# Transformer layer: latent attention, Fourier and convolution mixing, routed experts

A Trainium2 kernel in Tile, and a series of changes to it. Each change is traced through the code, then its result is given.

The kernel normalises 1024 tokens, projects them with matmuls whose operands are split into a high and a low F32R part, and builds conv, Fourier and eight attention heads' outputs in `oT`. An output projection, a router and 32 expert blocks with an overflow loop follow, and a last loop normalises the result. In the attention part TensorE runs in the order of the code under `tc.manual_schedule`, while ScalarE and VectorE evacuate PSUM, ScalarE forms exponentials, and both prepare operands together with GpSimd. Large SBUF tiles share the slots of the tags in `SLOTS` ("W" 7, "H" 16, "L" 10, "O" 8, "M" 6), and PSUM has three "acc" and two "sm" slots. Data dependences and slot releases are turned into waits automatically, so when every slot of its tag is held, a tile's first write waits until an earlier tile of its tag has had its last reader.

## The inputs

The reference program's inputs, by name, type and shape:

~~~text
x: float32 [1, 1024, 1024]
ln_in_g: float32 [1024]
ln_in_b: float32 [1024]
w_in: float32 [1, 1024, 1696]
g_q: float32 [1, 384]
g_kv: float32 [1, 256]
w_uq: float32 [1, 384, 8, 96]
w_ukv: float32 [1, 256, 8, 128]
w_conv: float32 [1, 3, 256]
w_out: float32 [1, 1024, 1024]
ln1_g: float32 [1, 1024]
ln1_b: float32 [1, 1024]
w_group: float32 [1, 1024, 4]
b_group: float32 [1, 4]
w_router: float32 [1, 1024, 4, 8]
b_router: float32 [1, 4, 8]
w_gate: float32 [1, 4, 8, 1024, 256]
w_up: float32 [1, 4, 8, 1024, 256]
w_down: float32 [1, 4, 8, 256, 1024]
ln2_g: float32 [1, 1024]
ln2_b: float32 [1, 1024]
~~~

## The kernel

This version passes the check below. Parts that the changes do not touch are left out, as marked.

~~~python
import numpy as np
from concourse import bass, mybir
F32 = mybir.dt.float32
F32R = mybir.dt.float32r
BF16 = mybir.dt.bfloat16
I32 = mybir.dt.int32
U32 = mybir.dt.uint32
AF = mybir.ActivationFunctionType
ALU = mybir.AluOpType
AX = mybir.AxisListType
PSUM = bass.MemoryType.PSUM
DRAM = bass.MemoryType.DRAM
P = 128
NTOK = 1024
D = 1024
NT = NTOK // P
KD = D // P
H = 8
QR = 384
KVR = 256
NE = 32
BLK = P
NOV = 15
EMPTY = 4096.0
ALPHA = 2.0 ** 0.25
SCALE = 96 ** -0.5
LN_EPS = 1e-5
RMS_EPS = 1e-6
RF = 4
NF = NTOK // RF
LEAD = 4
HOLD = 2
GA = 6
def constants():
# ... lines 35 to 39 left out
    c["ropec"] = np.ascontiguousarray(np.tile(np.concatenate([cos, cos], 0), (4, 1)).astype(np.float32))
    c["ropes"] = np.ascontiguousarray(np.tile(np.concatenate([-sin, sin], 0), (4, 1)).astype(np.float32))
# ... lines 42 to 69 left out
def layout(i):
# ... lines 71 to 82 left out
    def col(v):
        return v.reshape(-1, P).T
# ... lines 85 to 89 left out
    def wqt(cols):
        return cols.reshape(3, P, P).transpose(1, 0, 2).reshape(P, 3 * P)
    qt = [wqt(wq[:, 2 * hp:2 * hp + 2, :64].reshape(QR, P)) for hp in range(4)]
    qt += [wqt(wq[:, 4 * j:4 * j + 4, 64:].reshape(QR, P)) for j in range(2)]
    z["wq"] = np.stack(qt)
# ... lines 95 to 107 left out
def build(tc, nc, A, dbg=None, stop=None):
    import contextlib
    V, S, G, T = nc.vector, nc.scalar, nc.gpsimd, nc.tensor
    ctx = contextlib.ExitStack()
    cp = ctx.enter_context(tc.tile_pool(name="cp", bufs=1))
    tp = ctx.enter_context(tc.tile_pool(name="tp", bufs=1))
    sp = ctx.enter_context(tc.tile_pool(name="sp", bufs=2))
    dp = ctx.enter_context(tc.tile_pool(name="dp", bufs=1, space=DRAM))
    pp = ctx.enter_context(tc.tile_pool(name="pp", bufs=1, space=PSUM))
    SLOTS = {"W": 7, "H": 16, "L": 10, "O": 8, "M": 6}
    def dump(name, ap):
        if dbg and name in dbg:
            nc.sync.dma_start(A[name], ap)
    def f32(ap):
        return ap.bitcast(F32)
    def big(tag, name, dt=F32, shape=(P, 1024)):
        return tp.tile(list(shape), dt, name=name, tag=tag, bufs=SLOTS[tag])
    def acc(name="acc"):
        return pp.tile([P, 1024], F32, name=name, tag="acc", bufs=3)
    def sm(name="sm"):
        return pp.tile([P, 512], F32, name=name, tag="sm", bufs=2)
    def s2(name, shape=(P, 512)):
        return sp.tile(list(shape), F32, name=name, tag="s2", bufs=4)
    def qtile(name, dt=F32):
        return sp.tile([P, 512], dt, name=name, bufs=1)
    def split(src, hi, lo):
        S.activation(hi, src, AF.Copy)
        V.tensor_sub(lo, src, f32(hi))
    def mm3(out, lh, ll, rh, rl, start, stop):
        T.matmul(out, lh, rh, start=start, stop=False)
        T.matmul(out, lh, rl, start=False, stop=False)
        T.matmul(out, ll, rh, start=False, stop=stop)
    def half(i):
        return slice(512 * i, 512 * i + 512)
    def tok(t):
        return slice(t * P, (t + 1) * P)
    ident = cp.tile([P, P], F32, name="ident")
    nc.scalar.dma_start(ident, A["ident"])
    vec = cp.tile([P, 43], F32, name="vec")
# ... lines 147 to 150 left out
    eps = cp.tile([P, 2], F32, name="eps")
    V.memset(eps[:, 0:1], LN_EPS)
    V.memset(eps[:, 1:2], RMS_EPS)
    ones = cp.tile([P, P], F32, name="ones")
    V.memset(ones, 1.0)
    bd = big("L", "bd", F32, (P, 2 * P))
    negi = cp.tile([NT, NT], F32, name="negi")
    ah_d = dp.tile([NTOK, D], F32, name="ah_d")
    h1_d = dp.tile([NTOK, D], F32, name="h1_d")
    y_d = dp.tile([2 * NTOK, D], F32, name="y_d")
    def stats(src):
        st = sp.tile([P, 2, 6], F32, name="st", bufs=4)
        for j in range(2):
            V.bn_stats(st[:, j], src[:, half(j)])
        mv = sp.tile([P, 2], F32, name="mv", bufs=4)
        V.bn_aggr(mv, st)
        rs = sp.tile([P, 1], F32, name="rs", bufs=4)
        S.activation(rs, mv[:, 1:2], AF.Sqrt, bias=eps[:, 0:1])
        V.reciprocal(rs, rs)
        return mv[:, 0:1], rs
# ... lines 171 to 174 left out
    def load_w(j):
        n = 512 if j == "pe" else 1024
        raw = big("W", "wr", F32, (P, n))
        nc.sync.dma_start(raw, A["wpe"] if j == "pe" else A["wt"][j])
        wts[j] = [raw, n]
    def split_w(j):
        raw, n = wts[j]
        wh, wl = big("W", "wh", F32R, (P, n)), big("W", "wl", F32R, (P, n))
        split(raw, wh, wl)
        wts[j] = (wh, wl)
# ... lines 185 to 197 left out
    def ln_tile(t):
        mu, rs = stats(xt[t])
        if t % 2 == 0:
            V.tensor_scalar(xt[t], xt[t], mu, rs, op0=ALU.subtract, op1=ALU.mult)
        else:
            nb = sp.tile([P, 1], F32, name="nb")
            V.tensor_scalar(nb, mu, rs, -1.0, op0=ALU.mult, op1=ALU.mult)
            S.activation(xt[t], xt[t], AF.Identity, bias=nb, scale=rs)
    def scaled_residual(t):
        al = big("M", "al")
        G.tensor_tensor(al, xt[t], ag, ALU.mult)
        G.tensor_tensor(al, al, ab, ALU.add)
        nc.sync.dma_start(ah_d[tok(t)], al)
    def transp(hf_, k):
        ps = sm("tr")
        for j in range(4):
            T.transpose(ps[:, tok(j)], xt[4 * hf_ + j][:, tok(k)], ident)
        h = s2("hf")
        S.activation(h, ps, AF.Identity, bias=lnb[:, k:k + 1], scale=lng[:, k:k + 1])
        V.tensor_copy(hh[k][:, half(hf_)], h)
        V.tensor_sub(hl[k][:, half(hf_)], h, f32(hh[k][:, half(hf_)]))
    IP = {}
    def inproj_half(j, i):
        wh, wl = wts[j]
        m = 64 if j == "pe" else P
        if j not in IP:
            IP[j] = acc("ip")
        for k in range(KD):
            mm3(IP[j][:m, half(i)], wh[:, k * m:(k + 1) * m], wl[:, k * m:(k + 1) * m], hh[k][:, half(i)],
                hl[k][:, half(i)], k == 0, k == KD - 1)
    def inproj(j):
        for i in range(2):
            inproj_half(j, i)
        return IP[j]
# ... lines 232 to 244 left out
    for k in range(KD):
        transp(1, k)
    S.activation(ag, ag, AF.Copy, scale=ALPHA)
    S.activation(ab, ab, AF.Copy, scale=ALPHA)
    for t in range(NT):
        scaled_residual(t)
# ... lines 251 to 256 left out
    def fourier_in(ct, ps):
        fT = big("L", "fT")
        S.activation(fT, ps, AF.Copy)
        av = [big("L", "fa", F32, (P, 4, 256)) for _ in range(2)]
        for t in range(8):
            ps = sm("fc")
            T.matmul(ps[:, :256], fT[:, tok(t)], bd, start=True, stop=True)
            S.activation(av[t // 4][:, t % 4], ps[:, :256], AF.Copy)
        return av
    def butterfly(av):
# ... lines 267 to 274 left out
        u = [big("M", "fu", F32, (P, 2, 2, 256)) for _ in range(2)]
        us = [u[0][:, 0], u[0][:, 1], u[1][:, 0], u[1][:, 1]]
        G.tensor_tensor(us[0], p_, pp_, ALU.add)
        G.tensor_tensor(us[2], p_, pp_, ALU.subtract)
        G.tensor_tensor(us[1][:, :, 0:128], m_[:, :, 0:128], mm_[:, :, 128:256], ALU.subtract)
        G.tensor_tensor(us[1][:, :, 128:256], m_[:, :, 128:256], mm_[:, :, 0:128], ALU.add)
        G.tensor_tensor(us[3][:, :, 0:128], m_[:, :, 0:128], mm_[:, :, 128:256], ALU.add)
        G.tensor_tensor(us[3][:, :, 128:256], m_[:, :, 128:256], mm_[:, :, 0:128], ALU.subtract)
        fu.append(us)
    ft = {}
    def load_ft(k1):
        ft[k1] = big("W", "ftab", F32, (P, 2, 2, NF))
        nc.sync.dma_start(ft[k1].rearrange("p a b n -> p (a b n)"), A["ft"][k1])
    def fourier_out(k1, ct):
        if oT[6 + ct] is None:
            oT[6 + ct] = big("O", "oF")
        ov = oT[6 + ct].rearrange("p (k r) -> p r k", r=RF)
        ps = sm("fy")
        n = 0
        for be in range(2):
            for ri in range(2):
                T.matmul(ps[:, :NF], fu[ct][k1][:, be, 128 * ri:128 * ri + 128], ft[k1][:, be, ri], start=n == 0,
                         stop=n == 3)
                n += 1
        S.activation(ov[:, k1], ps[:, :NF], AF.Copy)
    fa0 = fourier_in(0, IP[5])
    inproj_half(0, 0)
# ... lines 302 to 305 left out
    class Latent:
        def __init__(self, n):
            self.n, self.cf, self.sq = n, [], None
        def add(self, ps):
            c = big("O", "cf")
            V.tensor_copy(c, ps)
            s = big("O", "sq")
            S.activation(s, ps, AF.Square)
            if self.sq is not None:
                G.tensor_tensor(s, s, self.sq, ALU.add)
            self.sq = s
            self.cf.append(c)
        def norm(self):
            self.rst = big("O", "rst")
            for i in range(2):
                ps = sm("ms")
                T.matmul(ps, ones, self.sq[:, half(i)], start=True, stop=True)
                S.activation(self.rst[:, half(i)], ps, AF.Sqrt, bias=eps[:, 1:2], scale=1.0 / self.n)
                V.reciprocal(self.rst[:, half(i)], self.rst[:, half(i)])
        def done(self):
            out = []
            for c in self.cf:
                V.tensor_mul(c, c, self.rst)
                ch, cl = big("L", "ch", F32R), big("L", "cl", F32R)
                split(c, ch, cl)
                out.append((ch, cl))
            return out
# ... lines 333 to 354 left out
    ropek = [big("O", "ropek", F32, (32, 1024)) for _ in range(2)]
    nc.sync.dma_start(ropek[0], A["ropec"][0:32])
    nc.sync.dma_start(ropek[1], A["ropes"][0:32])
    inproj("pe")
    lq.norm()
# ... lines 360 to 362 left out
    V.tensor_add(kr, kr, k2)
    S.activation(kr, kr, AF.Copy, scale=SCALE)
    krs = big("O", "krs")
    krh, krl = krs[0:32], krs[32:64]
    S.activation(krh.bitcast(F32R), kr, AF.Copy)
    V.tensor_sub(krl, kr, krh)
    split_w(7)
# ... lines 370 to 372 left out
    cvs[0] = big("O", "cs")
    S.activation(cvs[0], IP[7], AF.Copy)
    cq = lq.done()
    split_w(8)
    load_w(9)
    def conv_mid(j, ps):
        up = big("O", "up")
        V.tensor_mul(up, ps, cvs[j])
        y = big("O", "oC")
        V.tensor_scalar(y, up, wconv[:, 3 * j + 1:3 * j + 2], None, op0=ALU.mult)
        V.scalar_tensor_tensor(y[:, 1:], up[:, :NTOK - 1], wconv[:, 3 * j:3 * j + 1], y[:, 1:], op0=ALU.mult, op1=ALU.add)
        V.scalar_tensor_tensor(y[:, :NTOK - 1], up[:, 1:], wconv[:, 3 * j + 2:3 * j + 3], y[:, :NTOK - 1],
                               op0=ALU.mult, op1=ALU.add)
        oT[4 + j] = y
    inproj(8)
    conv_mid(0, IP[8])
    split_w(9)
    load_w(10)
    inproj(9)
    V.tensor_mul(oT[4], IP[9], oT[4])
    split_w(10)
    load_w(11)
    inproj(10)
    cvs[1] = big("O", "cs")
    S.activation(cvs[1], IP[10], AF.Copy)
    split_w(11)
    load_w(12)
    inproj(11)
    conv_mid(1, IP[11])
    split_w(12)
    def load_kv(name, tag):
        raw = big("W", name + "r")
        nc.sync.dma_start(raw, A[name])
        rv = raw.rearrange("p (a k c) -> p a k c", k=2, c=P if name == "wk" else 512)
        for k in range(2):
            G.tensor_scalar(rv[:, :, k], rv[:, :, k], gkv[:, k:k + 1], 0.0, op0=ALU.mult, op1=ALU.add)
        h_, l_ = big(tag, name + "h", F32R), big(tag, name + "l", F32R)
        split(raw, h_, l_)
        return h_, l_
    wvh, wvl = load_kv("wv", "W")
    wkh, wkl = load_kv("wk", "M")
    inproj(12)
    V.tensor_mul(oT[5], IP[12], oT[5])
    for n, (ch, cl) in enumerate(ckv + cq):
        dump(f"cn{n}", f32(ch))
    dump("kr", krh)
    dE = {n: big("H", n, F32R) for n in ("QE", "QEl", "KE", "KEl")}
    sets = []
    for s in range(2):
        d = {n: big("H", f"{n}{s}", F32R) for n in ("QO", "QOl", "KO", "KOl")}
        d.update(dE)
        sets.append(d)
    vv = [big("H", "v", F32, (P, 2, 512)) for _ in range(4)]
    def const_rows(d, e, zero, one, pe, eng=None):
        eng = eng or G
        for n in ("K" + e, "K" + e + "l", "Q" + e + "l"):
            eng.memset(f32(d[n][zero]), 0.0)
        eng.memset(f32(d["K" + e][one]), 1.0)
        V.tensor_copy(d["K" + e][pe], krh)
        V.tensor_copy(d["K" + e + "l"][pe], krl)
    def qw(j):
        raw = qtile("wqr")[:, :3 * P]
        nc.sync.dma_start(raw, A["wq"][j])
        for k in range(3):
            G.tensor_scalar(raw[:, tok(k)], raw[:, tok(k)], gq[:, k:k + 1], 0.0, op0=ALU.mult, op1=ALU.add)
        wh, wl = qtile("wqh", F32R)[:, :3 * P], qtile("wql", F32R)[:, :3 * P]
        split(raw, wh, wl)
        return wh, wl
    def qproj(w):
        ps = acc("qp")
        for i in range(2):
            for k in range(3):
                mm3(ps[:, half(i)], w[0][:, tok(k)], w[1][:, tok(k)], cq[k][0][:, half(i)], cq[k][1][:, half(i)],
                    k == 0, k == 2)
        return ps
    def qnope(hp, ps):
        d = sets[hp % 2]
        S.activation(d["QE"][0:64], ps[0:64], AF.Copy)
        V.tensor_sub(d["QEl"][0:64], ps[0:64], f32(d["QE"][0:64]))
        S.activation(d["QO"][64:128], ps[64:128], AF.Copy)
        V.tensor_sub(d["QOl"][64:128], ps[64:128], f32(d["QO"][64:128]))
    pes = []
    swap = [(i + 16) % 32 for i in range(32)]
    ropes = {}
    def qpe(ps, tag="M"):
        r1, r2 = big("W", "r1"), big("W", "r2")
        V.tensor_mul(r1, ps, ropes["c"])
        V.stream_shuffle(r2, ps, swap)
        V.tensor_mul(r2, r2, ropes["s"])
        G.tensor_tensor(r1, r1, r2, ALU.add)
        rh, rl = big(tag, "rh", F32R), big(tag, "rl", F32R)
        split(r1, rh, rl)
        pes.append((rh, rl))
    def place_pe(hp):
        d = sets[hp % 2]
        rh, rl = pes[hp // 2]
        b = 64 * (hp % 2)
        S.activation(d["QE"][64:96], f32(rh[b:b + 32]), AF.Copy)
        V.tensor_copy(d["QEl"][64:96], f32(rl[b:b + 32]))
        if hp == 0:
            G.tensor_copy(d["QO"][0:32], rh[b + 32:b + 64])
        else:
            S.activation(d["QO"][0:32], f32(rh[b + 32:b + 64]), AF.Copy)
        V.tensor_copy(d["QOl"][0:32], f32(rl[b + 32:b + 64]))
    def kproj(hp):
        ps = acc("kp")
        for i in range(2):
            for k in range(2):
                ks = slice(hp * 256 + k * P, hp * 256 + (k + 1) * P)
                mm3(ps[:, half(i)], wkh[:, ks], wkl[:, ks], ckv[k][0][:, half(i)], ckv[k][1][:, half(i)], k == 0, k == 1)
        return ps
    def knope(hp, ps):
        d = sets[hp % 2]
        for n, r in (("KE", slice(0, 64)), ("KO", slice(64, 128))):
            S.activation(d[n][r], ps[r], AF.Copy, scale=SCALE)
            V.scalar_tensor_tensor(d[n + "l"][r], ps[r], SCALE, f32(d[n][r]), op0=ALU.mult, op1=ALU.subtract)
    def rows(h):
        if h % 2 == 0:
            return slice(0, 104), slice(96, 128), slice(96, 104)
        return slice(0, 128), slice(32, 64), slice(32, 40)
    def operands(h):
        d = sets[(h // 2) % 2]
        e = "E" if h % 2 == 0 else "O"
        return d["Q" + e], d["Q" + e + "l"], d["K" + e], d["K" + e + "l"]
    mxs = {}
    def max_tile(h, t):
        q, _, k, _ = operands(h)
        r, z, m = rows(h)
        if t == 0:
            G.memset(f32(q[z]), 0.0)
            mxs[h] = sp.tile([P, NT], F32, name="mx")
        ps = acc("mp")
        for i in range(2):
            T.matmul(ps[:, half(i)], q[r, tok(t)], k[r, half(i)], start=True, stop=True)
        V.tensor_reduce(mxs[h][:, t:t + 1], ps, AX.X, ALU.max)
    def max_rows(h):
        q = operands(h)[0]
        m = rows(h)[2]
        ps = sm("mt")
        T.transpose(ps[0:NT, 0:P], mxs[h], ident)
        V.tensor_tensor(q[m].rearrange("r (t j) -> r t j", t=NT),
                        negi[:, :, None].to_broadcast([NT, NT, P]),
                        ps[0:NT, None, 0:P].to_broadcast([NT, NT, P]), ALU.mult)
    def vproj(t):
        ps = acc("vp")[:, 0:512] if t == 7 else sm("vp")
        for k in range(2):
            mm3(ps, ckv[k][0][:, tok(t)], ckv[k][1][:, tok(t)], wvh[:, half(k)], wvl[:, half(k)], k == 0, k == 1)
        S.activation(vv[t // 2][:, t % 2], ps, AF.Copy)
    pvs, prob, ssums = {}, {}, {}
    def score(h, t):
        q, ql, k, kl = operands(h)
        r = rows(h)[0]
        ps = acc("sc")
        for i in range(2):
            mm3(ps[:, half(i)], k[r, tok(t)], kl[r, tok(t)], q[r, half(i)], ql[r, half(i)], True, True)
        p = big("W", "p")
        S.activation(p, ps, AF.Exp)
        prob[h, t] = p
        if t == 1:
            ssums[h] = big("W", "ssum")
            G.tensor_tensor(ssums[h], prob[h, 0], p, ALU.add)
        elif t > 1:
            G.tensor_tensor(ssums[h], ssums[h], p, ALU.add)
    def pv(h, t):
        if t == 0:
            pvs[h] = sm("pv")
        p = prob.pop((h, t))
        for i in range(2):
            T.matmul(pvs[h][64 * i:64 * i + 64], vv[t // 2][:, t % 2, 64 * h:64 * h + 64], p[:, half(i)],
                     start=t == 0, stop=t == NT - 1)
    def finish(h):
        dn = sm("dn")
        for i in range(2):
            T.matmul(dn[64 * i:64 * i + 64], ones[:, 0:64], ssums[h][:, half(i)], start=True, stop=True)
        num, rec = s2("num"), s2("rec")
        S.activation(num, pvs[h], AF.Copy)
        S.activation(rec, dn, AF.Copy)
        for i in range(2):
            V.reciprocal(rec[:, 256 * i:256 * i + 256], rec[:, 256 * i:256 * i + 256])
        if h % 2 == 0:
            oT[h // 2] = big("O", "oM")
        o = oT[h // 2][64 * (h % 2):64 * (h % 2) + 64]
        for i in range(2):
            hs = slice(64 * i, 64 * i + 64)
            V.tensor_mul(o[:, half(i)], num[hs], rec[hs])
    w1 = qw(4)
    ropes["c"], ropes["s"] = big("O", "ropec"), big("O", "ropes")
    nc.sync.dma_start(ropes["c"], A["ropec"])
    nc.sync.dma_start(ropes["s"], A["ropes"])
    order = contextlib.ExitStack()
    order.enter_context(tc.manual_schedule(engines={mybir.EngineType.PE}))
    qpe(qproj(w1), "O")
    w0 = qw(0)
    const_rows(sets[0], "E", slice(96, 128), slice(96, 104), slice(64, 96))
    knope(0, kproj(0))
    for t in range(2):
        vproj(t)
    qnope(0, qproj(w0))
    const_rows(sets[0], "O", slice(32, 64), slice(32, 40), slice(0, 32))
    place_pe(0)
    w2 = qw(5)
    load_ft(0)
    load_ft(1)
    for t in range(2, 6):
        vproj(t)
    for k1 in range(RF):
        if k1 >= 2:
            load_ft(k1)
        for ct in range(2):
            max_tile(0, 2 * k1 + ct)
            fourier_out(k1, ct)
    const_rows(sets[1], "O", slice(32, 64), slice(32, 40), slice(0, 32))
    warm = sp.tile([P, 1], F32, name="warm", bufs=1)
    S.activation(warm, eps[:, 0:1], AF.Exp)
    vproj(6)
    max_rows(0)
    vproj(7)
    woh, wol, wraw = [None] * KD, [None] * KD, [None] * KD
    def load_wo(m):
        wraw[m] = big("M", "wor")
        nc.sync.dma_start(wraw[m], A["wo"][m])
    def split_wo(m):
        woh[m], wol[m] = big("H", f"woh{m}", F32R), big("H", f"wol{m}", F32R)
        split(wraw[m], woh[m], wol[m])
    MAXES = [{0: (0,), 1: (1,), 2: (2,), 3: (3, 4), 4: (5,), 5: (6, 7)}, {3: (0, 1), 4: (2, 3), 5: (4, 5), 6: (6, 7)}]
    wn = None
    for h in range(H):
        if h == 6:
            for m in range(6):
                load_wo(m)
        nxt = h + 1
        odd = h % 2 == 1 and nxt < H
        early = h % 2 == 0 and nxt < H - 1
        for t in range(NT):
            score(h, t)
            if h == 0 and t == 2:
                qpe(qproj(w2))
            if odd and t == 0:
                knope(nxt // 2, kproj(nxt // 2))
                place_pe(nxt // 2)
            us = MAXES[h % 2].get(t, ()) if nxt < H else ()
            for u in us[:1]:
                max_tile(nxt, u)
            if h % 2 == 1 and t < 2:
                pv(h - 1, 6 + t)
            if h > 0 and t == 2:
                finish(h - 1)
            if t >= 2:
                pv(h, t - 2)
            for u in us[1:]:
                max_tile(nxt, u)
            if nxt < H and t == 6 + h % 2:
                max_rows(nxt)
            if early and t == 4:
                wn = qw(nxt // 2 + 1)
            if early and t == 7:
                qnope(nxt // 2 + 1, qproj(wn))
            if odd and t == 7:
                pv(h, 6)
                pv(h, 7)
            if h == 6 and t in (3, 6):
                split_wo(t // 3 - 1)
            if h == 7 and t in (3, 6):
                split_wo(t // 3 + 1)
    pv(H - 1, 6)
    pv(H - 1, 7)
    finish(H - 1)
    order.close()
    for k in range(8):
        dump(f"oT{k}", oT[k])
    if stop == "1B":
        ctx.close()
        return
    for m in (6, 7):
        load_wo(m)
    g1, b1 = big("L", "g1"), big("L", "b1")
    nc.sync.dma_start(g1, A["rows"][2:3].to_broadcast([P, D]))
    nc.sync.dma_start(b1, A["rows"][3:4].to_broadcast([P, D]))
    io = cp.tile([P, 310], F32, name="io")
    nc.sync.dma_start(io, A["io"])
    iorow, tri = io[:, 0:128], io[:, 128:256]
    ids = io[:, 256:288].rearrange("p (j c t) -> p c j t", j=2, c=2)
    m128, n16 = io[:, 288:295], io[:, 295:310]
    kept_w = qtile("wql")
    wr = kept_w[:, :KD * 36].rearrange("p (k c) -> p k c", k=KD)
    nc.sync.dma_start(kept_w[:, :KD * 36], A["wr"])
    brt = cp.tile([P, 36], F32, name="brt")
    nc.sync.dma_start(brt, A["br"].to_broadcast([P, 36]))
    wcs = cp.tile([P, 36], F32, name="wcs")
    lg = cp.tile([P, NT, 40], F32, name="lg")
    V.memset(lg[:, :, 36:40], -3.0e38)
    oh, ol, al = {}, {}, {}
    def kept(shape, name, dt=F32):
        return cp.tile([P] + list(shape), dt, name=name)
    def view(v, **ns):
        ks = " ".join(ns)
        return v.rearrange(f"p ({ks}) -> p {ks}", **dict(list(ns.items())[1:]))
    def bc(ap, *shape):
        return ap.to_broadcast([P] + list(shape))
    OH = view(qtile("wqr"), c=2, t=NT, g=4, e=8)
    OHf = OH.rearrange("p c t g e -> p c t (g e)")
    cpre = qtile("wqh")
    ltb, oneb = cpre[:, 0:64].bitcast(BF16), cpre[:, 64:128].bitcast(BF16)
    C, pre = (view(cpre[:, o:o + 128].bitcast(BF16), t=NT, e=NE) for o in (128, 256))
    V.tensor_copy(ltb, tri)
    V.tensor_copy(oneb, ones)
    wts_, ptok = (view(kept_w[:, 288 + 16 * j:304 + 16 * j], c=2, t=NT) for j in range(2))
    tabs, cw, cz = kept_w[:, 320:384], kept_w[:, 384:416], kept_w[:, 416:448]
    idx = view(kept_w[:, 448:512].bitcast(I32), j=2, e=NE)
    nov, ove = kept((1,), "nov", I32), kept((NOV,), "ove", I32)
    idxo, cwo, czo = kept((2, NOV), "idxo", I32), kept((NOV,), "cwo"), kept((NOV,), "czo")
    ig, isc = idx[:, 0], idx[:, 1]
    top = view(cpre[:, 384:512], j=2, t=NT, k=8)
    class Scratch:
        def __init__(self, name, n=1024):
            self.t, self.n, self.c = (big("W", name) if n > 512 else s2(name)), 0, n
        def __call__(self, *shape):
            n = int(np.prod(shape))
            v = self.t[:, self.n:self.n + n]
            self.n += n
            assert self.n <= self.c, (self.n, shape)
            return v if len(shape) == 1 else view(v, **{f"a{i}": k for i, k in enumerate(shape)})
    def router_constants():
        ps = sm("rb")
        wb = view(s2("wb")[:, :KD * 36], k=KD, c=36)
        V.tensor_tensor(wb, wr, l1b[:, :, None].to_broadcast([P, KD, 36]), ALU.mult)
        V.tensor_tensor(wr, wr, l1g[:, :, None].to_broadcast([P, KD, 36]), ALU.mult)
        red = s2("red")
        for n, w in enumerate((wb, wr)):
            V.tensor_reduce(red[:, 36 * n:36 * n + 36], w.rearrange("p k c -> p c k"), AX.X, ALU.add)
        T.matmul(ps[:, 0:72], ones, red[:, 0:72], start=True, stop=True)
        V.tensor_add(brt, ps[:, 0:36], brt)
        V.tensor_copy(wcs, ps[:, 36:72])
    def load_al(t):
        al[t] = big("M", "al2")
        nc.sync.dma_start(al[t], ah_d[tok(t)])
    def split_o(t):
        oh[t], ol[t] = big("W", "oh", F32R, (P, KD, P)), big("W", "ol", F32R, (P, KD, P))
        for m in (4, 5, 6, 7, 0, 1, 2, 3):
            S.activation(oh[t][:, m], oT[m][:, tok(t)], AF.Copy)
            V.tensor_sub(ol[t][:, m], oT[m][:, tok(t)], f32(oh[t][:, m]))
    def op_part(ps, t, m, i, first, last):
        mm3(ps[:, half(i)], oh[t][:, m], ol[t][:, m], woh[m][:, half(i)], wol[m][:, half(i)], first, last)
    class Token:
        def __init__(self, t):
            self.t = t
        def half(self, i):
            x = al[self.t]
            if i == 0:
                self.st = sp.tile([P, 2, 6], F32, name="st", bufs=4)
            V.tensor_add(x[:, half(i)], self.ps[i][:, half(i)], x[:, half(i)])
            V.bn_stats(self.st[:, i], x[:, half(i)])
        def norm(self):
            t, x = self.t, al[self.t]
            mv = sp.tile([P, 2], F32, name="mv", bufs=4)
            V.bn_aggr(mv, self.st)
            rs = self.rs = sp.tile([P, 1], F32, name="rs", bufs=4)
            S.activation(rs, mv[:, 1:2], AF.Sqrt, bias=eps[:, 0:1])
            V.reciprocal(rs, rs)
            nb = self.nb = sp.tile([P, 1], F32, name="nbm", bufs=4)
            V.tensor_scalar(nb, mv[:, 0:1], rs, -1.0, op0=ALU.mult, op1=ALU.mult)
            h1 = big("M", "h1")
            cut = 640 if t == NT - 1 else D
            for e, c in ((G, slice(0, cut)), (V, slice(cut, D))):
                if c.start < D:
# ... lines 738 to 742 left out
        def transpose(self, qs=(0, 1)):
            if qs[0] == 0:
                self.xT = big("W", "xT", F32, (P, KD, P))
            for q in qs:
                ps = sm("xtr")
                for k in range(4):
                    T.transpose(ps[:, tok(k)], al[self.t][:, tok(4 * q + k)], ident)
                S.activation(self.xT[:, 4 * q:4 * q + 4], view(ps, k=4, c=P), AF.Copy)
        def logits(self):
            ps = self.lg = sm("lg")[:, :36]
            for k in range(KD):
                T.matmul(ps, self.xT[:, k], wr[:, k], start=k == 0, stop=k == KD - 1)
        def choose(self):
# ... lines 756 to 772 left out
            if t == 0:
                V.tensor_copy(pre[:, 0], C[:, 0])
            else:
                V.tensor_tensor(pre[:, t], pre[:, t - 1], C[:, t], ALU.add)
        def place(self):
            t, s = self.t, self.s
            ps = sm("pos")[:, :NE]
            T.matmul(ps, ltb, C[:, t], start=True, stop=t == 0)
            if t > 0:
# ... lines 782 to 789 left out
        def table(self):
            ps = sm("tab")[:, :2 * NE]
            for c in range(2):
                T.matmul(ps, self.so[:, c], self.tv[:, c].rearrange("p j e -> p (j e)"), start=c == 0, stop=c == 1)
            if self.t == 0:
                V.tensor_copy(tabs, ps)
            elif self.t < NT - 1:
                V.tensor_tensor(tabs, ps, tabs, ALU.add)
            else:
                self.last = V.scalar_tensor_tensor(idx.rearrange("p j e -> p (j e)"), ps, EMPTY, tabs, op0=ALU.add, op1=ALU.add)
    def keep_scale(out, ix):
        V.tensor_tensor(out, ix[:, 1], ix[:, 0], ALU.subtract)
        V.tensor_scalar(out, out, -ALPHA / NTOK, ALPHA, op0=ALU.mult, op1=ALU.add)
    def combine_weights():
# ... lines 804 to 806 left out
        V.tensor_tensor(ex[:, :, 4], top[:, 1, :, 1], top[:, 1, :, 0], ALU.subtract)
        S.activation(ex, ex, AF.Exp)
        V.tensor_reduce(gs, ex[:, :, 0:4], AX.X, ALU.add)
        V.tensor_scalar(m1, ex[:, :, 4], 1.0, None, op0=ALU.add)
# ... lines 811 to 817 left out
    def slot_rows(so, key, c):
        for t in range(NT):
            V.tensor_scalar(so[:, t], iorow, key[:, c, t:t + 1], None, op0=ALU.is_equal)
    def slot_mm(ps, so, val, c):
        for t in range(NT):
            T.matmul(ps, so[:, t], val(c, t), start=c + t == 0, stop=c + t == NT)
    def slot_sum(so, key, val, n, out):
        ps = sm("tab")[:, :n]
        for c in range(2):
            slot_rows(so, key, c)
            slot_mm(ps, so, val, c)
        V.tensor_copy(out, ps)
    STAGES = [[(Token.transpose, 2), (Token.logits, 6), (Token.choose, 6), (Token.place, 11), (Token.table, 14)],
# ... lines 831 to 853 left out
    for t in range(NT):
        d = max(part[t, i][-1] for i in range(2))
        for i in range(2):
            hooks.setdefault(part[t, i][-1] if t == NT - 1 else d, []).append((Token.half, t, i))
        hooks.setdefault(d, []).append((Token.norm, t))
        if t < NT - 1:
# ... lines 860 to 862 left out
    with tc.manual_schedule(engines={mybir.EngineType.PE}):
        for n, (t, m, i) in enumerate(seq):
            if n == min(part[t, i][0] for i in range(2)):
                ps = acc("op")
                tk[t].ps = [ps, acc("op") if t == NT - 1 else ps]
                if t + 2 < NT:
                    load_al(t + 2)
                    split_o(t + 2)
            op_part(tk[t].ps[i], t, m, i, n == part[t, i][0], n == part[t, i][-1])
            if n == len(seq) - 3:
                tk[NT - 1].transpose((0,))
            for f, k, *a in hooks.get(n, ()):
                f(tk[k], *a)
        tk[NT - 1].transpose((1,))
# ... lines 877 to 886 left out
    def overflow_counts():
        s, s3 = Scratch("ro"), Scratch("rx")
        q7, cnt = s(NE, 7), s(NE)
        ps = sm("cnt")
        T.matmul(ps[:, :NE], oneb, pre[:, NT - 1], start=True, stop=True)
        V.tensor_copy(cnt, ps[:, :NE])
# ... lines 893 to 897 left out
        V.tensor_copy(ovn, sa[:, 16:])
        cur, nxt = sa, sb
        for sh in (1, 2, 4, 8, 16):
            V.tensor_tensor(nxt[:, 16:], cur[:, 16:], cur[:, 16 - sh:16 - sh + NE], ALU.add)
            cur, nxt = nxt, cur
        end = cur[:, 16:]
        V.tensor_scalar(nov, end[:, NE - 1:NE], 1.0, None, op0=ALU.max)
# ... lines 905 to 919 left out
    def overflow_table(obt):
# ... lines 921 to 930 left out
        for c in range(2):
            ps = sm("tab")[:, :3 * NOV]
            for t in range(NT):
                T.matmul(ps, so[:, t], tv[:, c, t].rearrange("p j e -> p (j e)"), start=t == 0, stop=t == NT - 1)
            if c == 0:
# ... lines 936 to 938 left out
                yield
            else:
                V.tensor_tensor(tab.rearrange("p j e -> p (j e)"), ps, half_.rearrange("p j e -> p (j e)"), ALU.add)
        V.tensor_scalar(idxo, tab[:, 0:2], EMPTY, None, op0=ALU.add)
# ... lines 943 to 945 left out
    WTAGS = ["L"] * 8 + ["H"] * 16
    SPLITS = (0, 1, 2, 3, 4, 5)
    OVB = 4
    POOLLO = (1, 4)
    wcount = [0]
    def wtile(name):
        n = wcount[0]
        wcount[0] += 1
        return big(WTAGS[n % len(WTAGS)], name)
    EW, xe, scat = {}, {}, []
    def load_e(b, src, hold=6):
        EW[b] = [wtile("we") for _ in range(6)]
        fetch(b, src, hold)
    def fetch(b, src, hold=6):
        for j in range(6):
            n, o = ("wgu", 1024 * j) if j < 4 else ("wd", 1024 * (j - 4))
            with tc.issue_after(tk[NT - 1].stored.ins) if j >= hold else contextlib.nullcontext():
                nc.sync.dma_start(EW[b][j], src(n, slice(o, o + 1024)))
    def static_src(e):
        return lambda n, s: A[n][e][:, s]
    def dynamic_src(e):
        return lambda n, s: A[n][bass.ds(e, 1), :, s].rearrange("o p c -> p (o c)")
    def gather(b, g, idx):
        G.indirect_dma_start(out=g, out_offset=None, in_=h1_d, in_offset=bass.IndirectOffsetOnAxis(ap=idx, axis=0),
                             bounds_check=NTOK - 1, oob_is_err=False)
    ES = {}
    def split_e(b, j):
        if j not in SPLITS:
            ES[b, j] = EW[b][j], None
            return
        wh, wl = (big("W" if j == 4 else "O", n, F32R) for n in ("eh", "el"))
        S.activation(wh, EW[b][j], AF.Copy)
        (G if j in POOLLO else V).tensor_tensor(wl, EW[b][j], f32(wh), ALU.subtract)
        ES[b, j] = wh, wl
    def xtrans(b, g):
        xh, xl = big("W", "xe", F32R), big("W", "xe", F32R)
        for q in range(2):
            ps = sm("xtr")
            for k in range(4):
                T.transpose(ps[:, tok(k)], g[:, tok(4 * q + k)], ident)
            S.activation(xh[:, half(q)], ps, AF.Copy)
            V.tensor_sub(xl[:, half(q)], ps, f32(xh[:, half(q)]))
        xe[b] = xh, xl
    def emm(out, x, w, ks, cs, start, stop):
        mm3(out, x[0][:, ks], x[1][:, ks], w[0][:, cs], w[1][:, cs], start, stop)
    def gate_up(b):
        ps = acc("gu")
        for k in range(KD):
            emm(ps[:, 0:512], xe[b], ES[b, k // 2], tok(k), half(k % 2), k == 0, k == KD - 1)
        return ps
    def hidden(ps, w):
        sh = s2("sh")
        S.activation(sh[:, 0:256], ps[:, 0:256], AF.Silu)
        V.scalar_tensor_tensor(sh[:, 256:512], ps[:, 256:512], w, sh[:, 0:256], op0=ALU.mult, op1=ALU.mult)
        return sh[:, 256:512]
    HT = {}
    def htrans(b, hd):
        ps = sm("htr")
        for k in range(2):
            T.transpose(ps[:, tok(k)], hd[:, tok(k)], ident)
        hT = sp.tile([P, 512], F32R, name="hT", tag="s2", bufs=4)
        S.activation(hT[:, :256], ps[:, :256], AF.Copy)
        V.tensor_sub(hT[:, 256:], ps[:, :256], f32(hT[:, :256]))
        HT[b] = hT
    def down(b, g, z, idx):
        hT = HT.pop(b)
        ps = acc("dn")
        for i in range(2):
            for k in range(2):
                emm(ps[:, half(i)], (hT[:, 0:256], hT[:, 256:512]), ES[b, 4 + k], tok(k), half(i), k == 0, k == 1)
        y = big("M", "ye")
        V.scalar_tensor_tensor(y, g, z, ps, op0=ALU.mult, op1=ALU.add)
        return G.indirect_dma_start(out=y_d, out_offset=bass.IndirectOffsetOnAxis(ap=idx, axis=0), in_=y, in_offset=None,
                                    bounds_check=2 * NTOK - 1, oob_is_err=False)
    def column(t, b):
        return t[:, b:b + 1]
    NS = NE + 1
    stat = [(column(ig, b), column(isc, b), column(cw, b), column(cz, b)) for b in range(NE)]
    stat.append((idxo[:, 0, 0:1], idxo[:, 1, 0:1], column(cwo, 0), column(czo, 0)))
    gx = [big("M" if i < 4 else "L", f"gx{i}") for i in range(GA)]
    for i in range(GA):
        S.activation(gx[i], eps[:, 0:1].to_broadcast([P, D]), AF.Copy, scale=0.0)
    for b in range(NE):
        load_e(b, static_src(b), HOLD if b == 3 else 6)
    for b in range(GA):
        gather(b, gx[b], stat[b][0])
    with tc.issue_after(tk[NT - 1].last.ins):
        combine_weights()
    with tc.manual_schedule(engines={mybir.EngineType.PE}):
# ... lines 1035 to 1037 left out
        for b in range(NS + 1):
# ... lines 1039 to 1047 left out
            if b > 0:
# ... lines 1049 to 1051 left out
                scat.append(st)
            if b + GA - 1 < NS and b > 0:
                gather(b + GA - 1, gx[(b + GA - 1) % GA], stat[b + GA - 1][0])
            if b < NS:
# ... lines 1056 to 1072 left out
    with tc.For_i(1, n_ov, 1) as i:
# ... lines 1074 to 1076 left out
        ci, cf = sp.tile([P, 2], I32, name="ci"), sp.tile([P, 2], F32, name="cf")
# ... lines 1078 to 1089 left out
    for t in range(NT):
# ... lines 1091 to 1093 left out
        sc = sp.tile([P, 4], F32, name="sc", bufs=4)
        V.scalar_tensor_tensor(r, y0, 1.0, y1, op0=ALU.mult, op1=ALU.add, accum_out=sc[:, 0:1])
        V.tensor_scalar(sc[:, 1:2], sc[:, 0:1], -1.0 / D, None, op0=ALU.mult)
        junk = acc("junk")
        S.activation(junk, r, AF.Square, bias=sc[:, 1:2], accum_out=sc[:, 2:3])
        S.activation(sc[:, 3:4], sc[:, 2:3], AF.Sqrt, bias=eps[:, 0:1], scale=1.0 / D)
        V.reciprocal(sc[:, 3:4], sc[:, 3:4])
        V.scalar_tensor_tensor(r, r, sc[:, 1:2], g2, op0=ALU.add, op1=ALU.mult)
# ... lines 1102 to 1104 left out
def kernel(**inputs):
# ... lines 1106 to 1111 left out
    for name, a in arrays.items():
        aps[name] = nc.dram_tensor(name, a.shape, mybir.dt.from_np(a.dtype), kind="ExternalInput").ap()
    aps["out"] = nc.dram_tensor("out", (NTOK, D), F32, kind="ExternalOutput").ap()
# ... lines 1115 to 1119 left out
~~~

## The check

Each version is built for the chip and then run in the instruction-level simulator with its race detector on. The run must end, and the outputs must be finite and agree with the reference within bounds. A version can fail by a data race (a PSUM bank conflict among them), a semaphore race, a deadlock, NaN or inf, wrong values, a read of memory that it has not written, or a refusal by the build. The simulator fills memory that was never written with NaN and refuses most reads of bytes that still belong to an earlier tile. Tile gives a tile its slot at its first write; tiles of one tag take their slots in the order in which the code first writes them, while other ready work may be reordered; a deadlock over slots is found when the kernel is built.

## Change 1, to the kernel above

~~~diff
--- before.py
+++ after.py
@@ -582,11 +582,10 @@
             max_tile(0, 2 * k1 + ct)
             fourier_out(k1, ct)
     const_rows(sets[1], "O", slice(32, 64), slice(32, 40), slice(0, 32))
-    warm = sp.tile([P, 1], F32, name="warm", bufs=1)
-    S.activation(warm, eps[:, 0:1], AF.Exp)
-    vproj(6)
+    for t in range(6, 8):
+        vproj(t)
     max_rows(0)
-    vproj(7)
+    qpe(qproj(w2))
     woh, wol, wraw = [None] * KD, [None] * KD, [None] * KD
     def load_wo(m):
         wraw[m] = big("M", "wor")
@@ -605,8 +604,6 @@
         early = h % 2 == 0 and nxt < H - 1
         for t in range(NT):
             score(h, t)
-            if h == 0 and t == 2:
-                qpe(qproj(w2))
             if odd and t == 0:
                 knope(nxt // 2, kproj(nxt // 2))
                 place_pe(nxt // 2)
~~~

The change removes the `warm` Exp activation, places `vproj(6)` and `vproj(7)` together before `max_rows(0)`, and moves `qpe(qproj(w2))` from inside head 0 to just before the head loop. Two things are to be checked: whether `r1` and `r2` obtain "W" slots from tiles whose last readers come earlier in PE order, and whether `rh` and `rl` obtain "M" slots at the new point.

At the new `qpe(qproj(w2))`, the "W" tiles written since `load_kv` began are the raw `wv` and `wk`, `wvh`, `wvl`, the first `r1` and `r2`, and four `ftab`. The raw weights and the first `r1`, `r2` end in `split` or in `G.tensor_tensor(r1, r1, r2, ALU.add)`, which need no later matmul. `wvh` and `wvl` are last read by `vproj(7)`, and the last table by `fourier_out(3, 1)`; both stand earlier in the fixed PE order. Those six tiles leave one of 7 slots free and release theirs without any later matmul, so `r1` and `r2` are served before the first `p`.

`SLOTS["M"]` is 6: four `fu` tiles, `wkh` and `wkl`. Every `fu` tile is last read in the `for k1 in range(RF)` loop, ahead of the new point. Four slots come free and `rh`, `rl` take two, while `wkh`, `wkl` stay for `kproj(3)`.

`pes` still receives the `w1` pair first, so `place_pe(2)` reads `pes[1]`. `warm` had no reader.

Verdict: it passes the check.

Result: the version passed the check.

## Change 2, to the kernel above

~~~diff
--- before.py
+++ after.py
@@ -469,10 +469,7 @@
         b = 64 * (hp % 2)
         S.activation(d["QE"][64:96], f32(rh[b:b + 32]), AF.Copy)
         V.tensor_copy(d["QEl"][64:96], f32(rl[b:b + 32]))
-        if hp == 0:
-            G.tensor_copy(d["QO"][0:32], rh[b + 32:b + 64])
-        else:
-            S.activation(d["QO"][0:32], f32(rh[b + 32:b + 64]), AF.Copy)
+        S.activation(d["QO"][0:32], f32(rh[b + 32:b + 64]), AF.Copy)
         V.tensor_copy(d["QOl"][0:32], f32(rl[b + 32:b + 64]))
     def kproj(hp):
         ps = acc("kp")
@@ -514,7 +511,7 @@
                         negi[:, :, None].to_broadcast([NT, NT, P]),
                         ps[0:NT, None, 0:P].to_broadcast([NT, NT, P]), ALU.mult)
     def vproj(t):
-        ps = acc("vp")[:, 0:512] if t == 7 else sm("vp")
+        ps = sm("vp")
         for k in range(2):
             mm3(ps, ckv[k][0][:, tok(t)], ckv[k][1][:, tok(t)], wvh[:, half(k)], wvl[:, half(k)], k == 0, k == 1)
         S.activation(vv[t // 2][:, t % 2], ps, AF.Copy)
~~~

The change makes `place_pe` copy `QO[0:32]` with a ScalarE activation for every `hp`, and makes `vproj` use an `sm` tile for every `t`. Two things are to be checked: whether the two "sm" slots can serve `vproj(6)`, `max_rows(0)`, `vproj(7)` and the first `pv` in PE order, and whether the activation leaves in `QO[0:32]` the values that `rh` holds.

In PE order the "sm" tiles are `vp` of `vproj(6)`, `mt` of `max_rows(0)`, `vp` of `vproj(7)` and, at `t == 2` of head 0, `pv`; the tag has `bufs=2`. The first is read by `S.activation(vv[t // 2][:, t % 2], ps, AF.Copy)`, `mt` by one `V.tensor_tensor` after the eight earlier `max_tile(0, ...)` calls. `vproj(7)` therefore takes a slot that the activation of `vproj(6)` or the reader of `mt` frees, and `pv(0, 0)` finds one freed by another of these readers or by the activation of `vproj(7)`. None of these readers waits for a later matmul. `pvs[0]` then keeps one slot until `finish(0)`; `max_rows(1)` and `dn` use the other in turn.

For `hp == 0`, `b` is 0, so both forms read `rh[32:64]` and write `QO[0:32]`. `rh` was written as F32R by `split`. The Trainium skill, "ScalarE: Activation LUTs", gives ACTIVATE as `func(scale * in + bias)`; Copy with neither set returns its input, and a value already in F32R stays the same in the F32R tile `QO`. `QOl` still receives the matching `rl[32:64]`.

Verdict: it passes the check.

Result: the version passed the check.

## Change 3, on top of change 1

~~~diff
--- before.py
+++ after.py
@@ -454,13 +454,13 @@
     pes = []
     swap = [(i + 16) % 32 for i in range(32)]
     ropes = {}
-    def qpe(ps, tag="M"):
+    def qpe(ps):
         r1, r2 = big("W", "r1"), big("W", "r2")
         V.tensor_mul(r1, ps, ropes["c"])
         V.stream_shuffle(r2, ps, swap)
         V.tensor_mul(r2, r2, ropes["s"])
         G.tensor_tensor(r1, r1, r2, ALU.add)
-        rh, rl = big(tag, "rh", F32R), big(tag, "rl", F32R)
+        rh, rl = big("M", "rh", F32R), big("M", "rl", F32R)
         split(r1, rh, rl)
         pes.append((rh, rl))
     def place_pe(hp):
@@ -469,10 +469,7 @@
         b = 64 * (hp % 2)
         S.activation(d["QE"][64:96], f32(rh[b:b + 32]), AF.Copy)
         V.tensor_copy(d["QEl"][64:96], f32(rl[b:b + 32]))
-        if hp == 0:
-            G.tensor_copy(d["QO"][0:32], rh[b + 32:b + 64])
-        else:
-            S.activation(d["QO"][0:32], f32(rh[b + 32:b + 64]), AF.Copy)
+        S.activation(d["QO"][0:32], f32(rh[b + 32:b + 64]), AF.Copy)
         V.tensor_copy(d["QOl"][0:32], f32(rl[b + 32:b + 64]))
     def kproj(hp):
         ps = acc("kp")
@@ -514,7 +511,7 @@
                         negi[:, :, None].to_broadcast([NT, NT, P]),
                         ps[0:NT, None, 0:P].to_broadcast([NT, NT, P]), ALU.mult)
     def vproj(t):
-        ps = acc("vp")[:, 0:512] if t == 7 else sm("vp")
+        ps = sm("vp")
         for k in range(2):
             mm3(ps, ckv[k][0][:, tok(t)], ckv[k][1][:, tok(t)], wvh[:, half(k)], wvl[:, half(k)], k == 0, k == 1)
         S.activation(vv[t // 2][:, t % 2], ps, AF.Copy)
@@ -556,24 +553,22 @@
             hs = slice(64 * i, 64 * i + 64)
             V.tensor_mul(o[:, half(i)], num[hs], rec[hs])
     w1 = qw(4)
-    ropes["c"], ropes["s"] = big("O", "ropec"), big("O", "ropes")
+    ropes["c"], ropes["s"] = big("W", "ropec"), big("W", "ropes")
     nc.sync.dma_start(ropes["c"], A["ropec"])
     nc.sync.dma_start(ropes["s"], A["ropes"])
     order = contextlib.ExitStack()
     order.enter_context(tc.manual_schedule(engines={mybir.EngineType.PE}))
-    qpe(qproj(w1), "O")
+    qpe(qproj(w1))
     w0 = qw(0)
     const_rows(sets[0], "E", slice(96, 128), slice(96, 104), slice(64, 96))
     knope(0, kproj(0))
-    for t in range(2):
-        vproj(t)
     qnope(0, qproj(w0))
     const_rows(sets[0], "O", slice(32, 64), slice(32, 40), slice(0, 32))
     place_pe(0)
     w2 = qw(5)
     load_ft(0)
     load_ft(1)
-    for t in range(2, 6):
+    for t in range(6):
         vproj(t)
     for k1 in range(RF):
         if k1 >= 2:
@@ -607,17 +602,15 @@
             if odd and t == 0:
                 knope(nxt // 2, kproj(nxt // 2))
                 place_pe(nxt // 2)
-            us = MAXES[h % 2].get(t, ()) if nxt < H else ()
-            for u in us[:1]:
-                max_tile(nxt, u)
+            if nxt < H:
+                for u in MAXES[h % 2].get(t, ()):
+                    max_tile(nxt, u)
             if h % 2 == 1 and t < 2:
                 pv(h - 1, 6 + t)
             if h > 0 and t == 2:
                 finish(h - 1)
             if t >= 2:
                 pv(h, t - 2)
-            for u in us[1:]:
-                max_tile(nxt, u)
             if nxt < H and t == 6 + h % 2:
                 max_rows(nxt)
             if early and t == 4:
~~~

The change moves the rope tables to "W" and the first `rh`, `rl` to "M", defers two `vproj` calls, uses `sm` and ScalarE throughout, and groups each step's `max_tile` calls before `pv`. Two things are to be checked: whether "W" can hold `ropec` and `ropes` beside `wvh`, `wvl` and `ftab`, and whether "M" has slots for `rh`, `rl` beside `fu`, `wkh` and `wkl`.

`ropec` and `ropes` now stay in "W" until the second `qpe`, which stands after the Fourier loop. With `wvh`, `wvl` and the first two `ftab` they make six, and the first `r1` is the seventh of 7 slots. `load_ft(2)` is served once `split(r1, rh, rl)` has read `r1`, so "W" suffices only if `rh` and `rl` obtain theirs.

`SLOTS["M"]` is 6, and two `fu` tiles for each of two `ct` plus `wkh` and `wkl` hold all six when `split` is to write `rh`. `wkh` and `wkl` are read until `kproj(3)` in head 5. The tile `u[0]` serves `k1` 0 and 1, so the first `fu` slot comes free after `fourier_out(1, 0)`. PE order is fixed, and `max_tile(0, 0)` precedes every `fourier_out`. It reads `QE` rows 0 to 103, and `place_pe(0)` fills rows 64 to 95 from `rh`.

The circle is closed: `rh` waits for `fourier_out(1, 0)`, that matmul stands behind `max_tile(0, 0)`, which waits for `place_pe(0)`, which waits for `rh`. None of the six held "M" slots is ever released.

Verdict: it deadlocks.

Result: the version deadlocked.

~~~text
DeadlockException: Deadlock detected!
Tile g1_2993 (needed by I-2995, InstDMACopy from kernel.py::639) is waiting for a slot of tag 'L' of pool 'tp' (bufs=10); all of that tag's slots are held by ch_1027, ch_1032, ch_1037, ch_823, ch_828, cl_1028, cl_1033, cl_1038, cl_824, cl_829.
Tile rh_1402 (needed by I-1404, InstActivation from kernel.py::134) is waiting for a slot of tag 'M' of pool 'tp' (bufs=6); all of that tag's slots are held by fu_672, fu_673, fu_760, fu_761, wkh_1292, wkl_1293.
Tile ftab_1576 (needed by I-1577, InstDMACopy from kernel.py::287) is waiting for a slot of tag 'W' of pool 'tp' (bufs=7); all of that tag's slots are held by ftab_1480, ftab_1482, r1_1396, ropec_1371, ropes_1372, wvh_1284, wvl_1285.
[cut]
~~~

## Change 4, to the kernel above

~~~diff
--- before.py
+++ after.py
@@ -610,17 +610,15 @@
             if odd and t == 0:
                 knope(nxt // 2, kproj(nxt // 2))
                 place_pe(nxt // 2)
-            us = MAXES[h % 2].get(t, ()) if nxt < H else ()
-            for u in us[:1]:
-                max_tile(nxt, u)
+            if nxt < H:
+                for u in MAXES[h % 2].get(t, ()):
+                    max_tile(nxt, u)
             if h % 2 == 1 and t < 2:
                 pv(h - 1, 6 + t)
             if h > 0 and t == 2:
                 finish(h - 1)
             if t >= 2:
                 pv(h, t - 2)
-            for u in us[1:]:
-                max_tile(nxt, u)
             if nxt < H and t == 6 + h % 2:
                 max_rows(nxt)
             if early and t == 4:
~~~

The change issues all of a step's `max_tile` calls before `pv` and `finish`, where the second call previously followed them. Two things are to be checked: whether the three "acc" slots can serve a `score` tile and two consecutive `mp` tiles in the fixed PE order, and whether all eight columns of `mxs[nxt]` are written before the transpose in `max_rows(nxt)`.

`MAXES` names two columns at `t` 3 and 5 of even heads and at `t` 3 to 6 of odd heads; `finish(h - 1)` runs at `t == 2`, so the diff only swaps the second `max_tile` with `pv(h, t - 2)`. PE now writes `sc`, `mp`, `mp`: three tiles for three "acc" slots. `mp` is freed by `V.tensor_reduce`, which needs no later matmul. `sc` is freed by `S.activation(p, ps, AF.Exp)`, which needs a "W" slot. At these steps `p` of `t - 2`, `t - 1` and `t` and one `ssum` are live, plus `r1` and `r2` in head 0: at most 6 of 7, since `pv(h, t - 3)` and `finish(h - 1)` are already behind. The exponential therefore never waits for the `pv` that moved back, and the next `score` gets its slot.

Even heads issue columns 0 to 7 over `t` 0 to 5 and call `max_rows(nxt)` at `t == 6`. Odd heads issue them over `t` 3 to 6 and call it at `t == 7`. All eight reductions into `mxs[nxt]` precede the transpose in the code, and the transpose waits for them as their reader.

Verdict: it passes the check.

Result: the version passed the check.
